# A change to a kernel

A Trainium2 kernel in raw Bass. Each change is traced through the code before it is run; then its result is given, and at the end why.

## The inputs

From the reference program:

~~~python
D_MODEL = 1024
BATCH = 1
SEQ = 1024
DEPTH = 1
MLA_HEADS = 8
QK_NOPE = 64
QK_ROPE = 32
V_HEAD = 64
Q_LORA = 256
KV_LORA = 128
ROPE_THETA = 10000.0
Q_BLOCK = 128
MLA_WIDTH = MLA_HEADS * V_HEAD
RWKV_HEADS = 8
RWKV_HEAD = 64
RWKV_WIDTH = RWKV_HEADS * RWKV_HEAD
DECAY_LORA = 64
A_LORA = 64
GATE_LORA = 128
GN_EPS = 64e-5
N_BRANCHES = 2
MIX_WIDTH = MLA_WIDTH + RWKV_WIDTH
FFN_HIDDEN = 2816
CONV_WIDTH = 3
NORM_EPS = 1e-6
MLA_COLS = Q_LORA + KV_LORA + QK_ROPE
RWKV_COLS = 3 * RWKV_WIDTH + A_LORA + 2 * DECAY_LORA + 2 * GATE_LORA
GATE_COLS = N_BRANCHES * D_MODEL
IN_COLS = MLA_COLS + RWKV_COLS + GATE_COLS
N_MIXERS = 4
D_FF = 4 * D_MODEL
RMS_EPS = 1e-6
CONV_KERNEL = 31
SHORT_CONV = 3
FOX_HEADS = 16
FOX_HEAD_DIM = D_MODEL // FOX_HEADS
GLA_HEADS = 4
GLA_DK = D_MODEL // 2
GLA_DV = D_MODEL
GLA_DK_HEAD = GLA_DK // GLA_HEADS
GLA_DV_HEAD = GLA_DV // GLA_HEADS
GLA_GATE_RANK = 16
GLA_TAU = 16.0
GLA_CHUNK = 64
_drawn_inputs = setup_inputs
def setup_inputs(seed=0):
    out = dict(first_inputs(seed))
    for name, value in second_inputs(seed + 1).items():
        if name != "x":
            out[name + "_2"] = value
    return out
def setup_inputs(seed=0):
    import zlib
    import numpy as np
    out = dict(_drawn_inputs(seed))
    spreads = {}
    factors = {'b_gate': 3.178,
     'q_a_norm_g': 8.0,
     'kv_a_norm_g': 8.0,
     'qn_norm_g': 8.0,
     'qr_norm_g': 8.0,
     'kn_norm_g': 8.0,
     'kr_norm_g': 8.0,
     'w2': 64.0,
     'a0': 14.144,
     'ln_x_b': 30.069,
     'ffn_conv_b': 19.98,
     'a_b_in_2': 67.212,
     'a_conv_b_2': 59.531,
     'a_ln_b_2': 86.914,
     'a_b_out_2': 60.801,
     'a2': 3.703,
     'k_k': 24.317,
     'k_a': 8.0,
     'r_k': 4.833,
     'ln_x_g': 8.0,
     'norm_ffn_g': 5.502,
     'mix_norm_2': 26.4,
     'mlp_norm_2': 3.738,
     'a_ln_g_2': 32.294}
    for name, (base, spread) in spreads.items():
        noise = np.random.default_rng([zlib.crc32(name.encode()), seed]).standard_normal(out[name].shape)
        drawn = base * np.exp(spread * noise) if base else spread * noise
        out[name] = __import__('jax').numpy.asarray(drawn.astype(out[name].dtype))
    for name, factor in factors.items():
        out[name] = (out[name] * factor).astype(out[name].dtype)
    return out
~~~

## The kernel

This version passes the check below. Parts that the changes do not touch are left out, as marked.

~~~python
import math
import numpy as np
import concourse.bass as bass
from concourse import mybir
F32 = mybir.dt.float32
F32R = mybir.dt.float32r
I32 = mybir.dt.int32
OP = mybir.AluOpType
AF = mybir.ActivationFunctionType
AX = mybir.AxisListType.X
S = 1024
KB = 1024
KAPPA = math.exp(-0.5)
VC = {}
def _vcols():
    at = 0
# ... lines 17 to 25 left out
CC = {}
def _ccols():
    at = 0
# ... lines 29 to 40 left out
    c[:, CC["id64"]:CC["id64"] + 64] = np.tile(np.eye(64), (2, 1))
# ... lines 42 to 75 left out
TILES = (0, 7, 1, 6, 2, 5, 3, 4)
ATT = 0.49
# ... lines 78 to 80 left out
    def up(self, *key):
        self.n += 1
        if self.fixed:
            assert self.value[key] == self.n, (self.sem.name, key)
        else:
            assert key not in self.value, (self.sem.name, key)
            self.value[key] = self.n
        return self.sem, 1
    def by(self, *key):
        return self.sem, self.value[key] if self.fixed else 1
# ... lines 91 to 94 left out
class Landings:
    def __init__(self, nc, name, n):
        self.sems, self.value, self.k, self.fixed = [nc.alloc_semaphore(f"{name}{i}") for i in range(n)], {}, 0, False
    def up(self, *key):
        i, self.k = self.k, self.k + 1
        at = (self.sems[i % len(self.sems)], 16 * (i // len(self.sems) + 1))
        if self.fixed:
            assert self.value[key][1] == at[1], key
        else:
            assert key not in self.value, key
            self.value[key] = at
        return at[0], 16
    def before(self):
        return [(self.sems[self.k % len(self.sems)], 16 * (self.k // len(self.sems)))] if self.k >= len(self.sems) else []
    def by(self, *key):
        return self.value[key] if self.fixed else (self.sems[0], 16)
# ... lines 111 to 119 left out
        self.aps, self.free, self.k, self.at = aps, [[] for _ in aps], 0, {}
    def take(self, key, *empties):
        i, self.k = self.k % len(self.aps), self.k + 1
        before, self.free[i], self.at[key] = self.free[i], list(empties), i
        return self.aps[i], [sig.by(*k) for sig, *k in before]
    def bank(self, *key):
        return self.aps[self.at.get(key, 0)]
# ... lines 127 to 129 left out
    def then_inc(self, sem, n):
        pass
    def wait_ge(self, sem, n):
        pass
# ... lines 134 to 137 left out
def build(nc, A, out):
    base = -(-nc.sbuf_base // 64) * 64
    def sb(name, kb, shape, dt=F32):
        return nc.alloc_sbuf_tensor_at(name, shape, dt, offset=base + int(kb * 1024))
# ... lines 142 to 155 left out
    ps = nc.alloc_psum_tensor("ps", [128, 4096], F32)
    bank = [ps[:, 512 * i:512 * (i + 1)] for i in range(8)]
# ... lines 158 to 167 left out
    def K(name, n, o=0):
        return cc[:, CC[name] + o:CC[name] + o + n]
    def vec(name, i=0, p0=0, p1=128):
        return vc[p0:p1, VC[name] + i:VC[name] + i + 1]
    ident, ones = K("ident", 128), K("ones", 128)
# ... lines 173 to 579 left out
        for m, src in enumerate((QN, KN)):
# ... lines 581 to 740 left out
    NF = 10
    rwf = dram("rwf", [8, 128, NF * 512])
# ... lines 743 to 745 left out
    t_pre, v_pre, a_pre, g_pre, d_f = signals("t_pre"), signals("v_pre"), signals("a_pre"), signals("g_pre"), landings("d_f", 8)
    LO = (("a", 0, 128, 0, 0), ("yf", 0, 128, 0, 4), ("yb", 0, 64, 1, 1), ("gf", 0, 128, 2, 2), ("gb", 0, 128, 3, 3))
    def row(name):
# ... lines 749 to 756 left out
    def pre_pe(e):
        empty = {"r": (a_pre, "r"), "k": (v_pre, "k"), "v": (a_pre, "v"), "a": (v_pre, "a0"), "yf": (v_pre, "w0f"),
# ... lines 759 to 827 left out
    def pre_pool(e):
        for n in range(8):
# ... lines 830 to 840 left out
            e.tensor_tensor(f[:, 5, :], w[:, 6, :], row("ln_b"), OP.add).then_inc(*g_pre.up(n, "bonus"))
            e.wait_ge(*g_pre.by(n, "bonus"))
            e.wait_ge(*a_pre.by(n, "wb"))
            e.dma_start(rwf[TILES[n]], f[:, :, :].rearrange("p f c -> p (f c)")).then_inc(*d_f.up(n))
# ... lines 845 to 849 left out
    L2 = [[sb(f"L2{d}{i}", ((164, 170), (148, 176))[d][i], [128, 3, 512]) for i in range(2)] for d in range(2)]
    wring = banks(bank[0:4])
    t_w, v_w, a_w, g_w = ([signals(f"{x}_w{d}") for d in range(2)] for x in "tvag")
    d_l, d_n, d_ob = ([landings(f"{x}{d}", n) for d in range(2)] for x, n in (("d_l", 4), ("d_n", 9), ("d_ob", 1)))
    d_lng = landings("d_lng", 1)
    v_ini = signals("v_ini")
    class Way:
        def __init__(x, d, kb, kx, ky, kz):
            x.sghi = sb(f"sghi{d}", kb + 0, [128, 512], F32R)
            x.sglo = sb(f"sglo{d}", kb + 2, [128, 512], F32R)
# ... lines 860 to 895 stand in the diff
            return ap.rearrange("p (g s b) -> p g s b", s=2, b=b_)[:, :, s, :]
        return ap.rearrange("p h (g s b) -> p h g s b", s=2, b=b_)[:, :, :, s, :]
    def packed(ap, lev):
        return ap[:, 0:256].rearrange("p (h g b) -> p h g b", h=8, b=1 << lev)
    def wfields(d, s):
# ... lines 901 to 917 stand in the diff
            e.wait_ge(*t_w[d].by(s - 1, "D"))
# ... lines 919 to 933 stand in the diff
            b1 = wtake(e, d, s, "cum1", (a, s, "E3"))
            b2 = wtake(e, d, s, "D", (a, s, "eD"))
            for n, ap in enumerate((b0, b1)):
                e.matmul(ap, trir[:, 2 * d + n, :], x.sghi[:, :], start=True, stop=False)
                m = e.matmul(ap, trir[:, 2 * d + n, :], x.sglo[:, :], start=False, stop=True)
            m.then_inc(*t.up(s, "cum"))
# ... lines 940 to 997 stand in the diff
                ap = wtake(e, d, s, "X4", (v, s, "X", 4))
                for i in range(8):
                    for cc_ in range(2):
                        m = e.matmul(ap[cols(cc_), 32 * i:32 * (i + 1)], x.XT[cols(cc_), i, :],
                                     part(Y[cols(cc_), i, :], lev, d), start=True, stop=True)
                m.then_inc(*t.up(s, "X4"))
            ap = wtake(e, d, s, ("XT", lev), (v, s, "XT", lev))
            for i in range(8):
                for cc_ in range(2):
# ... lines 1007 to 1133 stand in the diff
            if s:
                e.wait_ge(*d_n[d].by(s - 1, "st"))
# ... lines 1136 to 1156 stand in the diff
            e.wait_ge(*t.by(s, "Y", lev))
# ... lines 1158 to 1165 stand in the diff
                e.tensor_tensor(Xs, packed(wring.bank(d, s, "X4"), lev), Xs, OP.add).then_inc(*v.up(s, "X", 4))
# ... lines 1167 to 1237 stand in the diff
            e.tensor_tensor(x.Os[:, :], x.Os[:, :], lng[:, :], OP.mult).then_inc(*g.up(s, "Oln"))
            e.wait_ge(*g.by(s, "Oln"))
            e.wait_ge(*d_l[d].by(s, "v"))
            e.wait_ge(*d_l[d].by(s, "g"))
            e.tensor_tensor(x.Os[:, :], x.Os[:, :], bon, OP.add).then_inc(*g.up(s, "Ob"))
            e.wait_ge(*g.by(s, "Ob"))
            e.tensor_tensor(x.Os[:, :], x.Os[:, :], gd, OP.mult).then_inc(*g.up(s, "Og"))
            e.wait_ge(*g.by(s, "Og"))
# ... lines 1246 to 1254 stand in the diff
            e.wait_ge(*d_n[d].by(s, "st"))
            e.wait_ge(*t_w[d].by(s, "SC", 1))
# ... lines 1257 to 1262 stand in the diff
    Vh = [sb(f"Vh{i}", 32 + 2 * i, [128, 8, 64]) for i in range(2)]
    Oh = [sb(f"Oh{i}", 36 + 2 * i, [64, 512]) for i in range(2)]
    st_m = sb("st_m", 40, [128, 64])
# ... lines 1266 to 1274 left out
    def vh_sp(e, h):
        if h >= 2:
            e.wait_ge(*t_at.by("O", 8 * h - 9))
        e.dma_start(Vh[h % 2][:, :, :], vds[:, :, 64 * h:64 * (h + 1)]).then_inc(*d_vh.up(h))
    def pt_pe(e, u, half):
# ... lines 1280 to 1330 left out
    def att_act(e, u, c):
# ... lines 1332 to 1345 left out
        elif u and u % 2 == 0:
# ... lines 1347 to 1349 left out
            e.wait_ge(*t_at.by("O", w))
            if k >= 2 and g % 2 == 0:
                e.wait_ge(*d_oa.by(k - 2))
            e.activation(Oh[k % 2][:, 256 * (g % 2):256 * (g % 2) + 256], bank[7][0:64, 0:256], AF.Copy).then_inc(*a_at.up("O", w))
    def att_pool(e, u, c):
        if c == 1 and u and u % 4 == 0:
# ... lines 1356 to 1358 left out
            e.wait_ge(*a_at.by("O", w))
            e.dma_start(oas[h // 2, 64 * (h % 2):64 * (h % 2) + 64, 512 * (g // 2):512 * (g // 2) + 512],
                        Oh[k % 2][:, :]).then_inc(*d_oa.up(k))
    def att_sp(e, u, c):
        if c == 0 and u < 64 and u >= 8:
            h, j = u // 8, u % 8
            if j == 1 and h < 7:
# ... lines 1366 to 1393 stand in the diff
        e.wait_ge(*a_pre.all())
        e.wait_ge(*g_pre.all())
    def stored(e):
        for w in d_f.all():
            e.wait_ge(*w)
    def scan_pe(e):
        e.wait_ge(*v_pre.all())
        e.wait_ge(*a_pre.all())
        e.wait_ge(*v_ini.by("S", 1))
        scan(e, w_pe, att_pe)
    def scan_dve(e):
# ... lines 1405 to 1411 stand in the diff
        stored(e)
        scan(e, w_act, att_act)
# ... lines 1414 to 1416 left out
        scan(e, w_pool, att_pool)
    def scan_sp(e):
# ... lines 1419 to 1426 stand in the diff
            qk_sp(e, h)
            vh_sp(e, h)
        scan(e, w_sp, att_sp)
    def scan_over(e):
        for d in range(2):
            e.wait_ge(*t_w[d].all())
            e.wait_ge(*v_w[d].all())
            e.wait_ge(*a_w[d].all())
            e.wait_ge(*g_w[d].all())
            for w in d_ob[d].all():
# ... lines 1437 to 1534 left out
    def mix_pe(e):
# ... lines 1536 to 1546 left out
        for n in range(8):
# ... lines 1548 to 1550 left out
            W, c0_, c1_ = weights(p, 8), 128 * (n % 2), 128 * (n % 2) + 128
# ... lines 1552 to 1569 left out
        for (p, n0), key, empty in zip(names, tiles, empties):
# ... lines 1571 to 1605 left out
    def down_pe(e, p, t, v, b):
        panel_pe(e, p)
        W = weights(p, 2)
# ... lines 1609 to 1620 left out
    def ffn_pe(e):
        for blk in range(11):
            for k in range(2):
# ... lines 1624 to 1626 left out
                W = weights(p, 8)
# ... lines 1628 to 1698 left out
    Y = sb("Yc", 152, [128, 8, S])
# ... lines 1700 to 1705 left out
    NV_ = 31 - NPE
# ... lines 1707 to 1717 left out
    def conv_pe(e):
        for ch in range(8):
            p = PIX[f"ci{ch}"]
            panel_pe(e, p)
            W = weights(p, 8)
# ... lines 1723 to 1779 left out
    def conv_act(e):
        e.wait_ge(*v_h.by(2, "lo", 7))
        n = 0
        for ch in range(8):
# ... lines 1784 to 1787 left out
            if ch == 7:
                for k in range(NPE):
                    if k >= 2:
                        e.wait_ge(*t_cv.by("taps", 7, k - 2))
                    e.activation(dl[k % 2][:, :], ident, AF.Copy,
                                 scale=vec("a_conv_w", 31 * 7 + NV_ + k)).then_inc(*a_cv.up("dg", 7, k))
# ... lines 1794 to 1798 left out
            for q in range(1, NV_):
# ... lines 1800 to 1802 left out
                e.activation(pp[q % 2][:, :], u[:, CUT + q:S + q], AF.Copy,
                             scale=vec("a_conv_w", 31 * ch + q)).then_inc(*a_cv.up("tap", ch, q))
            panels_after(panel_act, e, PIX[f"ci{ch}"])
            if ch < 7:
                for k in range(NPE):
                    if ch:
                        e.wait_ge(*t_cv.by("taps", ch - 1, k))
                    e.activation(dg[k][:, :], ident, AF.Copy,
                                 scale=vec("a_conv_w", 31 * ch + NV_ + k)).then_inc(*a_cv.up("dg", ch, k))
# ... lines 1812 to 1843 left out
                e.tensor_tensor(Y[:, ch, :], Y[:, ch, :], mrs, OP.subtract).then_inc(*v_ln.up("Y", ch))
# ... lines 1845 to 1848 left out
            e.tensor_scalar(mrs[:, hs(h)], ring.bank("var", h), 1.0 / KB, 1e-6, OP.mult, OP.add).then_inc(*v_ln.up("var", h))
# ... lines 1850 to 1862 left out
            e.tensor_tensor(Y[:, ch, :], Y[:, ch, :], mrs, OP.subtract).then_inc(*g_ln.up("Y", ch))
# ... lines 1864 to 2089 left out
    def cols(name, i, v):
        V[:v.shape[0], VC[name] + i] = v
# ... lines 2092 to 2129 left out
    R = wi[:, 416:2400]
# ... lines 2131 to 2183 left out
~~~

## The check

Each version is built for the chip and then run in the instruction-level simulator with its race detector on. The run must end, and the outputs must be finite and agree with the reference within bounds. A version can fail by a data race, a semaphore race, a deadlock, NaN or inf, wrong values, a read of memory that it has not written, or a refusal by the build. The simulator fills memory that was never written with NaN and refuses most reads of bytes that still belong to an earlier tile.

## Change 1, to the kernel above

~~~diff
--- before.py
+++ after.py
@@ -860,36 +860,41 @@
             x.BT = sb(f"BT{d}", kb + 4, [128, 4, 128])
             x.KT = sb(f"KT{d}", kb + 6, [128, 4, 128])
             x.Dn = sb(f"Dn{d}", kb + 0, [128, 2048])
+            x.X = sb(f"X{d}", kb + 0, [128, 8, 64])
+            x.Y = sb(f"Y{d}", kb + 2, [128, 8, 64])
             x.E1 = sb(f"E1{d}", kb + 8, [128, 512])
             x.E2 = sb(f"E2{d}", kb + 10, [128, 512])
+            x.WU = sb(f"WU{d}", kb + 8, [128, 8, 2, 64])
             x.E3 = sb(f"E3{d}", kb + 12, [128, 512])
-            x.At = sb(f"At{d}", kb + 14, [128, 512])
-            x.Rt = sb(f"Rt{d}", kb + 16, [128, 512])
-            x.Bt = sb(f"Bt{d}", kb + 18, [128, 512])
-            x.Kt = sb(f"Kt{d}", kb + 20, [128, 512])
-            x.AR = sb(f"AR{d}", kb + 22, [128, 4, 2, 128])
-            x.SC = sb(f"SC{d}", kb + 26, [128, 8, 4, 64])
-            x.X = sb(f"X{d}", kx, [128, 8, 64])
-            x.XT = sb(f"XT{d}", kx + 2, [128, 8, 64])
-            x.Y = sb(f"Y{d}", kx + 4, [128, 8, 64])
-            x.WT = sb(f"WT{d}", kx + 6, [128, 2, 4, 64])
-            x.DMm = sb(f"DMm{d}", ky, [128, 2, 4, 128])
-            x.Sb = sb(f"Sb{d}", ky + 4, [128, 4, 128])
-            x.Os = sb(f"Os{d}", ky + 6, [128, 512])
+            x.SC = sb(f"SC{d}", kb + 14, [128, 4, 5, 2, 64])
+            x.AP = sb(f"AP{d}", kb + 24, [128, 4, 2, 128])
+            x.AR = sb(f"AR{d}", kb + 28, [128, 4, 2, 192])
+            x.Rt = sb(f"Rt{d}", kx, [128, 512])
+            x.Kt = sb(f"Kt{d}", kx + 2, [128, 512])
+            x.RG = sb(f"RG{d}", kx + 4, [128, 2, 4, 128])
+            x.XT = sb(f"XT{d}", ky, [128, 8, 64])
+            x.H = sb(f"H{d}", ky + 2, [128, 2, 4, 64])
+            x.Os = sb(f"Os{d}", ky + 4, [128, 512])
+            x.St = [sb(f"St{d}{i}", ky + 6 + i, [128, 4, 64]) for i in range(2)]
             x.sc = sb(f"sc{d}", kz, [128, 64])
             x.Nc = sb(f"Nc{d}", kz + 0.25, [128, 8, 16])
             x.Xc = sb(f"Xc{d}", kz + 0.75, [128, 8, 16])
             x.pr = sb(f"pr{d}", kz + 1.25, [128, 8, 16])
-            x.PVs = x.E2[:, :].rearrange("p (h c) -> p h c", h=8)
             x.Y2 = x.E3[:, :].rearrange("p (h c) -> p h c", h=8)
-            x.Us = x.E3
+            x.At = x.AP[:, :, 0, :]
+            x.Bt = x.SC[:, :, 4, :, :].rearrange("t p h c -> t p (h c)")
     D = [Way(0, 42, 76, 84, 92), Way(1, 93.75, 154, 186, 162)]
-    HH = [(e, p) for e in range(2) for p in range(4)]
-    NP_ = 16
+    HH = [(h, p) for p in range(4) for h in range(2)]
+    KA, KR, BA, BR = range(4)
+    ROWS_OF = {"row0": range(1, 6), "row1": range(6, 10), "row2": range(10, 13), "row3": range(13, 16)}
     def tile_of(d, s):
         return s if d == 0 else 7 - s
     def cols(n):
         return slice(64 * n, 64 * (n + 1))
+    def head(h, p):
+        return slice(128 * p + 64 * h, 128 * p + 64 * h + 64)
+    def pairs(x):
+        return x.rearrange("t (p c) -> t p c", p=4)
     def part(ap, lev, s):
         b_ = 1 << lev
         if len(ap.shape) == 2:
@@ -901,17 +906,9 @@
         r_, k_, kk, b_, sg = (L1[d][:, i, :] for i in range(5))
         v_, bon, gd = (L2[d][s % 2][:, i, :] for i in range(3))
         return r_, k_, kk, b_, sg, v_, bon, gd
-    def load_sp(e, d, s):
-        if s >= 8:
-            return
+    def load1_sp(e, d, s):
         j = tile_of(d, s)
-        if s >= 2:
-            e.wait_ge(*g_w[d].by(s - 2, "Og"))
-            e.wait_ge(*t_w[d].by(s - 2, "O", 1))
         e.wait_ge(*d_f.by(TILES.index(j)))
-        o = L2[d][s % 2]
-        e.dma_start(o[:, 0:2, :].rearrange("p f c -> p (f c)"), rwf[j][:, 4 * 512:6 * 512]).then_inc(*d_l[d].up(s, "v"))
-        e.dma_start(o[:, 2, :], rwf[j][:, (7 + 2 * d) * 512:(8 + 2 * d) * 512]).then_inc(*d_l[d].up(s, "g"))
         if s:
             e.wait_ge(*v_w[d].by(s - 1, "Bt"))
             e.wait_ge(*g_w[d].by(s - 1, "Kt"))
@@ -919,15 +916,24 @@
         o = L1[d]
         e.dma_start(o[:, 0:4, :].rearrange("p f c -> p (f c)"), rwf[j][:, 0:4 * 512]).then_inc(*d_l[d].up(s, "r"))
         e.dma_start(o[:, 4, :], rwf[j][:, (6 + 2 * d) * 512:(7 + 2 * d) * 512]).then_inc(*d_l[d].up(s, "sg"))
+    def load2_sp(e, d, s):
+        j = tile_of(d, s)
+        e.wait_ge(*d_f.by(TILES.index(j)))
+        if s >= 2:
+            e.wait_ge(*g_w[d].by(s - 2, "Og"))
+            e.wait_ge(*t_w[d].by(s - 2, "H"))
+        o = L2[d][s % 2]
+        e.dma_start(o[:, 0:2, :].rearrange("p f c -> p (f c)"), rwf[j][:, 4 * 512:6 * 512]).then_inc(*d_l[d].up(s, "v"))
+        e.dma_start(o[:, 2, :], rwf[j][:, (7 + 2 * d) * 512:(8 + 2 * d) * 512]).then_inc(*d_l[d].up(s, "g"))
     def wtake(e, d, s, name, *empties):
         ap, waits = wring.take((d, s, name), *empties)
         for w in waits:
             e.wait_ge(*w)
         return ap
     def w_pe(e, d, s, c):
-        x, t, v, a = D[d], t_w[d], v_w[d], a_w[d]
+        x, t, v, a, g = D[d], t_w[d], v_w[d], a_w[d], g_w[d]
         r_, k_, kk, b_, sg, v_, bon, gd = wfields(d, s)
-        if c == 1:
+        if c == "cum":
             e.wait_ge(*v.by(s, "sglo"))
             e.wait_ge(*d_l[d].by(s, "r"))
             b0 = wtake(e, d, s, "cum0", (a, s, "E2"))
@@ -940,58 +946,60 @@
             for p in range(4):
                 m = e.matmul(b2[:, 2 * p:2 * p + 2], sg[:, 128 * p:128 * (p + 1)], K("ones2", 2), start=True, stop=True)
             m.then_inc(*t.up(s, "D"))
-        if c == 2:
-            for n, (name, src, sig) in enumerate((("At", x.At, v), ("Bt", x.Bt, v), ("Rt", x.Rt, g_w[d]), ("Kt", x.Kt, g_w[d]))):
-                ap = wtake(e, d, s, name, (a, s, name + "T") if n % 2 == 0 else (v, s, name + "T"))
+        if c == "turn":
+            for name, sig, empty in (("At", v, a), ("Bt", v, v), ("Rt", g, a), ("Kt", g, v)):
+                ap = wtake(e, d, s, name, (empty, s, name + "T"))
                 e.wait_ge(*sig.by(s, name))
                 for p in range(4):
-                    m = e.transpose(ap[:, 128 * p:128 * (p + 1)], src[:, 128 * p:128 * (p + 1)], ident)
+                    src = {"At": x.AP[:, p, 0, :], "Bt": x.SC[:, p, 4, :, :].rearrange("t h c -> t (h c)"), "Rt": x.Rt[:, 128 * p:128 * (p + 1)],
+                           "Kt": x.Kt[:, 128 * p:128 * (p + 1)]}[name]
+                    m = e.transpose(ap[:, 128 * p:128 * (p + 1)], src, ident)
                 m.then_inc(*t.up(s, name))
-        if c == 3:
+        if c == "scores":
             e.wait_ge(*a.by(s, "RtT"))
             e.wait_ge(*v.by(s, "KtT"))
             for half in range(2):
-                bb = [wtake(e, d, s, ("SC", half, q), (v, s, "SC", half, q)) for q in range(2)]
-                for cc_ in range(2):
-                    for q in range(2):
-                        p = 2 * half + q
-                        for w, y in ((x.BT, 0), (x.KT, 128)):
+                bb = [wtake(e, d, s, ("SC", half, h), (v, s, "SC", half, h)) for h in range(2)]
+                for q in range(2):
+                    p = 2 * half + q
+                    for w, y in ((x.KT, 0), (x.BT, 128)):
+                        for cc_ in range(2):
                             for h in range(2):
                                 m = e.matmul(bb[h][cols(cc_), 256 * q + y:256 * q + y + 128], w[cols(h), p, cols(cc_)],
-                                             x.AR[cols(h), p, cc_, :], start=True, stop=True)
+                                             x.AR[cols(h), p, cc_, 0:128], start=True, stop=True)
                 m.then_inc(*t.up(s, "SC", half))
-        if c == 4:
+        if c == "PV":
             e.wait_ge(*v.by(s, "SC", 1, 1))
             ap = wtake(e, d, s, "PV", (a, s, "PV"))
             e.wait_ge(*d_l[d].by(s, "v"))
             e.wait_ge(*d_l[d].by(s, "g"))
-            for cc_ in range(2):
-                for i, (h, p) in enumerate(HH):
-                    m = e.matmul(ap[cols(cc_), 64 * i:64 * (i + 1)], x.SC[cols(cc_), i, 2, :],
-                                 v_[cols(cc_), 128 * p + 64 * h:128 * p + 64 * h + 64], start=True, stop=True)
+            for i, (h, p) in enumerate(HH):
+                for cc_ in range(2):
+                    m = e.matmul(ap[cols(cc_), 64 * i:64 * (i + 1)], x.SC[cols(cc_), p, KA, h, :], v_[cols(cc_), head(h, p)],
+                                 start=True, stop=True)
             m.then_inc(*t.up(s, "PV"))
-        if c == 7:
-            e.wait_ge(*g_w[d].by(s, "XT"))
+        if c == "X":
+            e.wait_ge(*g.by(s, "XT"))
             ap = wtake(e, d, s, "X", (a, s, "X"))
             for i in range(8):
                 for cc_ in range(2):
                     m = e.matmul(ap[cols(cc_), 64 * i:64 * (i + 1)], x.XT[cols(cc_), i, :], K("id64", 64)[cols(cc_), :],
                                  start=True, stop=True)
             m.then_inc(*t.up(s, "X"))
-        if c in (8, 10):
-            lev = 4 if c == 8 else 5
-            if c == 8:
+        if c in ("Y4", "Y5"):
+            lev = int(c[1])
+            if lev == 4:
                 e.wait_ge(*a.by(s, "X"))
             else:
                 e.wait_ge(*v.by(s, "XT", 4))
             ap = wtake(e, d, s, ("Y", lev), (v, s, "Y", lev))
-            for i in range(8):
+            for i, (h, p) in enumerate(HH):
                 for cc_ in range(2):
-                    m = e.matmul(ap[cols(cc_), 32 * i:32 * (i + 1)], x.SC[cols(cc_), i, 0, :],
+                    m = e.matmul(ap[cols(cc_), 32 * i:32 * (i + 1)], x.SC[cols(cc_), p, BA, h, :],
                                  part(x.X[cols(cc_), i, :], lev, d), start=True, stop=True)
             m.then_inc(*t.up(s, "Y", lev))
-        if c in (9, 11):
-            lev = 4 if c == 9 else 5
+        if c in ("X4", "X5"):
+            lev = int(c[1])
             Y = (x.Y, x.Y2)[lev % 2]
             e.wait_ge(*v.by(s, "Y", lev))
             if lev < 5:
@@ -1007,127 +1015,154 @@
                     m = e.matmul(ap[cols(cc_), 32 * i:32 * (i + 1)], Y[cols(cc_), i, :],
                                  part(x.XT[cols(cc_), i, :], lev, 1 - d), start=True, stop=True)
             m.then_inc(*t.up(s, "XT", lev))
-        if c == 12:
+        if c == "WU":
             e.wait_ge(*v.by(s, "XT", 5))
-            bb = [wtake(e, d, s, ("W", n), (a, s, "W", n)) for n in range(2)]
+            e.wait_ge(*a.by(s, "PV"))
+            bb = [wtake(e, d, s, ("WU", n), ((a, v)[n], s, "WU", n)) for n in range(2)]
+            for n in range(2):
+                for i in range(4):
+                    for cc_ in range(2):
+                        m = e.matmul(bb[n][cols(cc_), 128 * i:128 * (i + 1)], x.XT[cols(cc_), 4 * n + i, :],
+                                     x.AP[cols(cc_), 2 * n + i // 2, :, cols(i % 2)], start=True, stop=True)
+                m.then_inc(*t.up(s, "WU", n))
+        if c == "RG":
+            e.wait_ge(*a.by(s, "WU", 0))
+            e.wait_ge(*v.by(s, "WU", 1))
+            bb = [wtake(e, d, s, ("RG", n), (v, s, "RG", n)) for n in range(2)]
+            for p in range(4):
+                for h in range(2):
+                    for cc_ in range(2):
+                        m = e.matmul(bb[cc_][cols(h), 128 * p:128 * (p + 1)], x.WU[cols(cc_), 2 * p + h, 0, :],
+                                     x.SC[cols(cc_), p, BR:BR + 2, h, :], start=True, stop=True)
+            m.then_inc(*t.up(s, "RG"))
+        if c == "OH":
+            Ob = wtake(e, d, s, "Oi", (a, s, "Oi"))
+            Hb = [wtake(e, d, s, ("H", n), (a, s, "H", n)) for n in range(2)]
             for i, (h, p) in enumerate(HH):
                 for cc_ in range(2):
-                    m = e.matmul(bb[cc_][cols(h), 64 * p:64 * (p + 1)], x.At[cols(cc_), 128 * p + 64 * h:128 * p + 64 * h + 64],
-                                 x.XT[cols(cc_), i, :], start=True, stop=True)
-            m.then_inc(*t.up(s, "W"))
-        if c in (13, 14):
-            n = c - 13
+                    e.matmul(Ob[cols(cc_), head(h, p)], x.SC[cols(cc_), p, KR, h, :], v_[cols(cc_), head(h, p)],
+                             start=i == 0, stop=False, skip_group_check=True)
+            for p in range(4):
+                for cc_ in range(2):
+                    for h in range(2):
+                        e.matmul(Hb[cc_][cols(h), 64 * p:64 * (p + 1)], x.Kt[cols(cc_), head(h, p)],
+                                 v_[cols(cc_), head(h, p)], start=p == 0, stop=False, skip_group_check=True)
+            for i, (h, p) in enumerate(HH):
+                for cc_ in range(2):
+                    m = e.matmul(Ob[cols(cc_), head(h, p)], x.SC[cols(cc_), p, BR, h, :], x.WU[cols(cc_), i, 1, :],
+                                 start=False, stop=i == 7, skip_group_check=True)
+            m.then_inc(*t.up(s, "Oi"))
+            for p in range(4):
+                for cc_ in range(2):
+                    for h in range(2):
+                        m = e.matmul(Hb[cc_][cols(h), 64 * p:64 * (p + 1)], x.SC[cols(cc_), p, 4, h, :],
+                                     x.WU[cols(cc_), 2 * p + h, 1, :], start=False, stop=p == 3, skip_group_check=True)
+            m.then_inc(*t.up(s, "H"))
+        if c in ("S0", "S1"):
+            n = int(c[1])
             cc_ = n if d == 0 else 1 - n
-            q = cols(cc_)
             if n == 0:
-                e.wait_ge(*a.by(s, "PV"))
-                e.wait_ge(*a.by(s, "W", 1))
-            ap = wtake(e, d, s, ("U", n), (v, s, "U", n))
-            for i, (h, p) in enumerate(HH):
-                e.matmul(ap[q, 128 * p + 64 * h:128 * p + 64 * h + 64], x.XT[q, i, :], x.PVs[q, i, :], start=i == 0,
-                         stop=False, skip_group_check=True)
+                e.wait_ge(*v.by(s, "RG", 1))
             if s or n:
-                e.wait_ge(*(v.by(s, "S", n - 1) if n else v.by(s - 1, "S", 1)))
+                e.wait_ge(*(v.by(s, "S", 0) if n else v.by(s - 1, "S", 1)))
             else:
                 e.wait_ge(*v_ini.by("S", d))
+            ap = wtake(e, d, s, ("S", n), (v, s, "O", n, 0))
             for p in range(4):
-                m = e.matmul(ap[q, 128 * p:128 * (p + 1)], x.WT[:, cc_, p, :], x.Sb[:, p, :], start=False, stop=p == 3,
-                             skip_group_check=True)
-            m.then_inc(*t.up(s, "U", n))
-            Ob = wtake(e, d, s, ("O", n), (a, s, "O", n))
+                for h in range(2):
+                    m = e.matmul(ap[cols(h), 64 * p:64 * (p + 1)], x.RG[cols(h), cc_, p, 64:128], x.St[n][cols(h), p, :],
+                                 start=True, stop=True)
+            m.then_inc(*t.up(s, "S", n))
+            other = wtake(e, d, s, ("O", n), (v, s, "O", n, 1))
             for p in range(4):
-                m = e.matmul(Ob[q, 128 * p:128 * (p + 1)], x.AR[:, p, cc_, 64:128], x.Sb[:, p, :], start=p == 0, stop=False,
-                             skip_group_check=True)
-            m.then_inc(*t.up(s, "R", n))
-            for i, (h, p) in enumerate(HH):
-                f = slice(128 * p + 64 * h, 128 * p + 64 * h + 64)
-                e.matmul(Ob[q, f], x.SC[q, i, 3, :], v_[q, f], start=False, stop=False, skip_group_check=True)
-            ap = wtake(e, d, s, ("S", n), (v, s, "S+", n))
-            for p in range(4):
-                f = slice(128 * p, 128 * (p + 1))
-                e.matmul(ap[:, f], x.Kt[q, f], v_[q, f], start=p == 0, stop=False, skip_group_check=True)
-            e.wait_ge(*v.by(s, "U", n))
-            for p in range(4):
-                f = slice(128 * p, 128 * (p + 1))
-                m = e.matmul(ap[:, f], x.Bt[q, f], x.Us[q, f], start=False, stop=p == 3, skip_group_check=True)
-            m.then_inc(*t.up(s, "S", n))
-            for i, (h, p) in enumerate(HH):
-                f = slice(128 * p + 64 * h, 128 * p + 64 * h + 64)
-                m = e.matmul(Ob[q, f], x.SC[q, i, 1, :], x.Us[q, f], start=False, stop=i == 7, skip_group_check=True)
+                for h in range(2):
+                    o = ap[cols(cc_), 256 + 64 * p:256 + 64 * (p + 1)] if h == cc_ else other[cols(cc_), 64 * p:64 * (p + 1)]
+                    m = e.matmul(o, x.RG[cols(h), cc_, p, 0:64], x.St[n][cols(h), p, :], start=True, stop=True)
             m.then_inc(*t.up(s, "O", n))
     def w_act(e, d, s, c):
         x, t, a = D[d], t_w[d], a_w[d]
         r_, k_, kk, b_, sg, v_, bon, gd = wfields(d, s)
-        if c == 0:
+        if c == "split":
             e.wait_ge(*d_l[d].by(s, "r"))
             e.wait_ge(*d_l[d].by(s, "sg"))
             if s:
-                e.wait_ge(*v_w[d].by(s - 1, "row", 15))
+                e.wait_ge(*t.by(s - 1, "Y", 5))
             e.activation(x.sghi[:, :], sg, AF.Copy).then_inc(*a.up(s, "sghi"))
-        if c == 1:
+        if c == "cum":
             e.wait_ge(*t.by(s, "cum"))
             if s:
-                e.wait_ge(*v_w[d].by(s - 1, "var"))
-                e.wait_ge(*g_w[d].by(s - 1, "DM", 1))
-                e.wait_ge(*t.by(s - 1, "O", 1))
+                e.wait_ge(*t.by(s - 1, "H"))
             e.activation(x.E1[:, :], wring.bank(d, s, "cum0"), AF.Exp, scale=-KAPPA).then_inc(*a.up(s, "E1"))
             e.activation(x.E2[:, :], wring.bank(d, s, "cum0"), AF.Exp, scale=KAPPA).then_inc(*a.up(s, "E2"))
             e.activation(x.E3[:, :], wring.bank(d, s, "cum1"), AF.Exp, scale=-KAPPA).then_inc(*a.up(s, "E3"))
             e.wait_ge(*t.by(s, "D"))
-            e.activation(x.sc[:, 0:8], wring.bank(d, s, "D")[:, 0:8], AF.Exp, scale=-KAPPA).then_inc(*a.up(s, "eD"))
-        if c == 2:
+            if s >= 2:
+                e.wait_ge(*v_w[d].by(s - 2, "S", 1))
+            e.activation(x.sc[:, 8 * (s % 2):8 * (s % 2) + 8], wring.bank(d, s, "D")[:, 0:8], AF.Exp,
+                         scale=-KAPPA).then_inc(*a.up(s, "eD"))
+        if c == "turn":
             for n, name in ((0, "At"), (1, "Rt")):
                 e.wait_ge(*t.by(s, name))
-                if s and n == 0:
-                    e.wait_ge(*t.by(s - 1, "O", 1))
+                if s and n == 1:
+                    e.wait_ge(*v_w[d].by(s - 1, "RG", 1))
                 e.activation(x.AR[:, :, :, 64 * n:64 * n + 64],
                              wring.bank(d, s, name).rearrange("q (p c t) -> q p c t", p=4, c=2),
                              AF.Copy).then_inc(*a.up(s, name + "T"))
-        if c == 4:
+        if c == "PV":
             e.wait_ge(*t.by(s, "PV"))
-            e.wait_ge(*g_w[d].by(s, "Kt"))
-            e.activation(x.PVs[:, :, :].rearrange("p h c -> p (h c)"), wring.bank(d, s, "PV"), AF.Copy).then_inc(*a.up(s, "PV"))
-        if c == 7:
+            e.activation(x.AP[:, :, 1, :], pairs(wring.bank(d, s, "PV")),
+                         AF.Copy).then_inc(*a.up(s, "PV"))
+        if c == "X":
             e.wait_ge(*t.by(s, "X"))
             e.activation(x.X[:, :, :].rearrange("p h t -> p (h t)"), wring.bank(d, s, "X"), AF.Copy).then_inc(*a.up(s, "X"))
-        if c == 12:
-            e.wait_ge(*t.by(s, "W"))
+        if c == "WU":
+            e.wait_ge(*t.by(s, "WU", 0))
+            e.wait_ge(*(v_w[d].by(s - 1, "sum2") if s else v_w[d].by(s, "Nc0")))
+            e.activation(x.WU[:, 0:4, :, :].rearrange("p h m c -> p (h m c)"), wring.bank(d, s, ("WU", 0)),
+                         AF.Copy).then_inc(*a.up(s, "WU", 0))
+        if c == "OH":
+            e.wait_ge(*t.by(s, "Oi"))
+            if s:
+                e.wait_ge(*d_ob[d].by(s - 1))
+            e.activation(x.Os[:, :], wring.bank(d, s, "Oi"), AF.Copy).then_inc(*a.up(s, "Oi"))
+            e.wait_ge(*t.by(s, "H"))
+            if s:
+                e.wait_ge(*v_w[d].by(s - 1, "S+", 1))
             for n in range(2):
-                e.activation(x.WT[:, n, :, :].rearrange("q p t -> q (p t)"), wring.bank(d, s, ("W", n))[:, 0:256],
-                             AF.Copy).then_inc(*a.up(s, "W", n))
-        if c in (13, 14):
-            n = c - 13
-            q = cols(n if d == 0 else 1 - n)
-            e.wait_ge(*t.by(s, "O", n))
-            if s and n == 0:
-                e.wait_ge(*d_ob[d].by(s - 1))
-            e.activation(x.Os[q, :], wring.bank(d, s, ("O", n))[q, :], AF.Copy).then_inc(*a.up(s, "O", n))
-        if c == 15:
+                e.activation(x.H[:, n, :, :].rearrange("p q c -> p (q c)"), wring.bank(d, s, ("H", n))[:, 0:256],
+                             AF.Copy).then_inc(*a.up(s, "H", n))
+        if c == "post1":
             e.wait_ge(*v_w[d].by(s, "O-mu"))
+            e.wait_ge(*(v_w[d].by(s + 1, "Nc0") if s < 7 else t.by(s, "H")))
             e.activation(x.E1[:, :], x.Os[:, :], AF.Square).then_inc(*a.up(s, "O2"))
     def w_dve(e, d, s, c):
         x, t, v, a, g = D[d], t_w[d], v_w[d], a_w[d], g_w[d]
         r_, k_, kk, b_, sg, v_, bon, gd = wfields(d, s)
         sc = x.sc
-        if c == 0:
+        if c == "split":
             e.wait_ge(*a.by(s, "sghi"))
             e.tensor_tensor(x.sglo[:, :], sg, x.sghi[:, :].bitcast(F32), OP.subtract).then_inc(*v.up(s, "sglo"))
-        if c == 2:
+        if c == "mul":
             e.wait_ge(*a.by(s, "E3"))
-            e.scalar_tensor_tensor(out=x.At[:, :], in0=kk, scalar=-1.0, in1=x.E3[:, :], op0=OP.mult,
+            e.scalar_tensor_tensor(out=x.At, in0=pairs(kk), scalar=-1.0, in1=pairs(x.E3[:, :]), op0=OP.mult,
                                    op1=OP.mult).then_inc(*v.up(s, "At"))
-            e.tensor_tensor(x.Bt[:, :], b_, x.E2[:, :], OP.mult).then_inc(*v.up(s, "Bt"))
+            if s:
+                e.wait_ge(*t.by(s - 1, "H"))
+            e.tensor_tensor(x.Bt, pairs(b_), pairs(x.E2[:, :]), OP.mult).then_inc(*v.up(s, "Bt"))
+        if c == "turn":
             for name, dst in (("Bt", x.BT), ("Kt", x.KT)):
                 e.wait_ge(*t.by(s, name))
                 e.tensor_copy(dst[:, :, :].rearrange("q p t -> q (p t)"), wring.bank(d, s, name)).then_inc(*v.up(s, name + "T"))
-        if c == 3:
+        if c == "scores":
             for half in range(2):
                 e.wait_ge(*t.by(s, "SC", half))
                 for h in range(2):
-                    e.tensor_tensor(x.SC[:, 4 * h + 2 * half:4 * h + 2 * half + 2, :, :].rearrange("p h m t -> p h (m t)"),
-                                    wring.bank(d, s, ("SC", half, h)).rearrange("p (h m) -> p h m", h=2),
-                                    K("smask", 256, 256 * d)[:, None, :].broadcast_to([128, 2, 256]),
+                    e.tensor_tensor(x.SC[:, 2 * half:2 * half + 2, 0:4, h, :],
+                                    wring.bank(d, s, ("SC", half, h)).rearrange("p (q m t) -> p q m t", q=2, m=4),
+                                    K("smask", 256, 256 * d).rearrange("p (m t) -> p m t", m=4)[:, None, :, :]
+                                    .broadcast_to([128, 2, 4, 64]),
                                     OP.mult).then_inc(*v.up(s, "SC", half, h))
+        if c == "Nc":
             e1v = x.E1[:, :].rearrange("p (h t) -> p h t", h=8)
             id16 = K("id16", 16)[:, None, :].broadcast_to([128, 8, 16])
             e.wait_ge(*g.by(s, "bm"))
@@ -1136,21 +1171,23 @@
             e.tensor_reduce(x.Nc[:, :, :], e1v.rearrange("p h (b t) -> p h t b", b=4), AX, OP.add).then_inc(*v.up(s, "Nc0"))
             e.wait_ge(*v.by(s, "Nc0"))
             e.tensor_tensor(x.Nc[:, :, :], x.Nc[:, :, :], id16, OP.add).then_inc(*v.up(s, "Nc"))
+            if s:
+                e.wait_ge(*g.by(s - 1, "XT"))
             e.tensor_copy(x.Xc[:, :, :], id16).then_inc(*v.up(s, "Xc"))
-        if c in (5, 6):
+        if c in ROWS_OF:
             Dv = x.Dn[:, :].rearrange("p (u h t) -> p h u t", u=16, h=8)
-            if c == 5:
+            if c == "row0":
                 for q in range(8):
                     e.wait_ge(*d_n[d].by(s, q))
                 e.wait_ge(*v.by(s, "Xc"))
-            for n in range(1, 9) if c == 5 else range(9, 16):
+            for n in ROWS_OF[c]:
                 y, u = (n, slice(0, n + 1)) if d == 0 else (15 - n, slice(15 - n, 16))
                 e.tensor_tensor(x.pr[:, :, 0:n + 1], x.Xc[:, :, u], Dv[:, :, u, y], OP.mult).then_inc(*v.up(s, "prod", n))
                 e.wait_ge(*v.by(s, "prod", n))
                 e.tensor_reduce(x.Xc[:, :, y:y + 1], x.pr[:, :, 0:n + 1], AX, OP.add).then_inc(*v.up(s, "row", n))
                 e.wait_ge(*v.by(s, "row", n))
-        if c in (8, 10):
-            lev = 4 if c == 8 else 5
+        if c in ("Y4", "Y5"):
+            lev = int(c[1])
             Y = (x.Y, x.Y2)[lev % 2]
             m = part(K("lmask", 64, 64 * (2 * d + lev - 4)), lev, d)
             m = m[:, None, :, :].broadcast_to([128, 8, 32 >> lev, 1 << lev])
@@ -1158,8 +1195,8 @@
             e.wait_ge(*g.by(s, "Y0", lev))
             e.tensor_tensor(part(Y[:, :, :], lev, d), packed(wring.bank(d, s, ("Y", lev)), lev), m,
                             OP.mult).then_inc(*v.up(s, "Y", lev))
-        if c in (9, 11):
-            lev = 4 if c == 9 else 5
+        if c in ("X4", "X5"):
+            lev = int(c[1])
             if lev < 5:
                 Xs = part(x.X[:, :, :], lev, d)
                 e.wait_ge(*t.by(s, "X4"))
@@ -1167,71 +1204,76 @@
             Xs = part(x.XT[:, :, :], lev, 1 - d)
             e.wait_ge(*t.by(s, "XT", lev))
             e.tensor_tensor(Xs, packed(wring.bank(d, s, ("XT", lev)), lev), Xs, OP.add).then_inc(*v.up(s, "XT", lev))
-        if c in (13, 14):
-            n = c - 13
+        if c == "WU":
+            e.wait_ge(*t.by(s, "WU", 1))
+            e.wait_ge(*g.by(s, "Kt"))
+            e.tensor_copy(x.WU[:, 4:8, :, :].rearrange("p h m c -> p (h m c)"),
+                          wring.bank(d, s, ("WU", 1))).then_inc(*v.up(s, "WU", 1))
+        if c == "RG":
+            e.wait_ge(*t.by(s, "RG"))
+            for n in range(2):
+                e.tensor_tensor(x.RG[:, n, :, :], wring.bank(d, s, ("RG", n)).rearrange("q (p t) -> q p t", p=4),
+                                x.AR[:, :, n, 64:192], OP.add).then_inc(*v.up(s, "RG", n))
+        if c in ("S0", "S1"):
+            n = int(c[1])
             cc_ = n if d == 0 else 1 - n
             q = cols(cc_)
-            e.wait_ge(*t.by(s, "U", n))
-            e.tensor_copy(x.Us[q, :], wring.bank(d, s, ("U", n))[q, :]).then_inc(*v.up(s, "U", n))
+            dm = sc[:, 8 * (s % 2):8 * (s % 2) + 8].rearrange("p (q c) -> p q c", q=4)[:, :, cc_:cc_ + 1]
             e.wait_ge(*t.by(s, "S", n))
-            e.tensor_tensor(x.Sb[:, :, :], wring.bank(d, s, ("S", n)).rearrange("q (p c) -> q p c", p=4), x.Sb[:, :, :],
-                            OP.add).then_inc(*v.up(s, "S+", n))
+            e.wait_ge(*a.by(s, "H", 1))
+            e.tensor_tensor(x.St[1 - n][:, :, :], wring.bank(d, s, ("S", n))[:, 0:256].rearrange("q (p c) -> q p c", p=4),
+                            x.H[:, cc_, :, :], OP.add).then_inc(*v.up(s, "S+", n))
             e.wait_ge(*v.by(s, "S+", n))
-            if n == 0:
-                e.wait_ge(*g.by(s, "DM", 1))
-            e.tensor_tensor(x.Sb[:, :, :], x.Sb[:, :, :], x.DMm[:, cc_, :, :], OP.mult).then_inc(*v.up(s, "S", n))
-        if c == 15:
-            e.wait_ge(*a.by(s, "O", 1))
+            e.tensor_tensor(x.St[1 - n][:, :, :], x.St[1 - n][:, :, :], dm.broadcast_to([128, 4, 64]),
+                            OP.mult).then_inc(*v.up(s, "S", n))
+            e.wait_ge(*t.by(s, "O", n))
+            Ov = x.Os[:, :].rearrange("t (p h c) -> t p h c", p=4, h=2)
+            for k, (h, o) in enumerate(((cc_, wring.bank(d, s, ("S", n))[:, 256:512]),
+                                        (1 - cc_, wring.bank(d, s, ("O", n))[:, 0:256]))):
+                e.tensor_tensor(Ov[q, :, h, :], o[q, :].rearrange("t (p c) -> t p c", p=4), Ov[q, :, h, :],
+                                OP.add).then_inc(*v.up(s, "O", n, k))
+        if c == "post1":
+            e.wait_ge(*v.by(s, "O", 1, 1))
             e.tensor_reduce(sc[:, 16:24], heads(x.Os[:, :]), AX, OP.add).then_inc(*v.up(s, "sum"))
             e.wait_ge(*v.by(s, "sum"))
             e.tensor_scalar(sc[:, 16:24], sc[:, 16:24], 1.0 / 64, None, OP.mult).then_inc(*v.up(s, "mu"))
             e.wait_ge(*v.by(s, "mu"))
             e.tensor_tensor(heads(x.Os[:, :]), heads(x.Os[:, :]), over(sc[:, 16:24]), OP.subtract).then_inc(*v.up(s, "O-mu"))
+        if c == "post2":
             e.wait_ge(*a.by(s, "O2"))
             e.tensor_reduce(sc[:, 24:32], heads(x.E1[:, :]), AX, OP.add).then_inc(*v.up(s, "sum2"))
             e.wait_ge(*v.by(s, "sum2"))
             e.tensor_scalar(sc[:, 24:32], sc[:, 24:32], 1.0 / 64, 64e-5, OP.mult, OP.add).then_inc(*v.up(s, "var"))
-        if c == 16:
+        if c == "post3":
             e.wait_ge(*g.by(s, "rstd"))
             e.tensor_tensor(heads(x.Os[:, :]), heads(x.Os[:, :]), over(sc[:, 32:40]), OP.mult).then_inc(*v.up(s, "On"))
     def w_pool(e, d, s, c):
         x, t, v, a, g = D[d], t_w[d], v_w[d], a_w[d], g_w[d]
         r_, k_, kk, b_, sg, v_, bon, gd = wfields(d, s)
-        if c == 2:
+        if c == "mul":
             e.wait_ge(*a.by(s, "E2"))
             e.tensor_tensor(x.Rt[:, :], r_, x.E1[:, :], OP.mult).then_inc(*g.up(s, "Rt"))
             e.tensor_tensor(x.Kt[:, :], k_, x.E2[:, :], OP.mult).then_inc(*g.up(s, "Kt"))
-            e.wait_ge(*a.by(s, "eD"))
-            if s:
-                e.wait_ge(*v.by(s - 1, "S", 1))
-            dm = x.sc[:, 0:8].rearrange("p (q c) -> p q c", q=4)
-            for n in range(2):
-                e.tensor_tensor(x.DMm[:, n, :, :], K("bd", 128)[:, None, :].broadcast_to([128, 4, 128]),
-                                dm[:, :, n:n + 1].broadcast_to([128, 4, 128]), OP.mult).then_inc(*g.up(s, "DM", n))
-        if c == 3:
+        if c == "PV":
             e.wait_ge(*v.by(s, "SC", 1, 1))
             e.wait_ge(*g.by(s, "Rt"))
-            e.tensor_tensor(x.E1[:, :].rearrange("p (h t) -> p h t", h=8), x.SC[:, :, 0, :],
-                            K("bm", 64)[:, None, :].broadcast_to([128, 8, 64]), OP.mult).then_inc(*g.up(s, "bm"))
-        if c == 6:
+            e.tensor_tensor(x.E1[:, :].rearrange("t (p h c) -> t p h c", p=4, h=2), x.SC[:, :, BA, :, :],
+                            K("bm", 64)[:, None, None, :].broadcast_to([128, 4, 2, 64]), OP.mult).then_inc(*g.up(s, "bm"))
+        if c == "spread":
             e.wait_ge(*v.by(s, "row", 15))
             if s:
-                e.wait_ge(*t.by(s - 1, "O", 1))
+                e.wait_ge(*t.by(s - 1, "WU", 1))
             e.tensor_tensor(x.XT[:, :, :].rearrange("p h (b t) -> p h b t", b=4),
                             x.Xc[:, :, None, :].broadcast_to([128, 8, 4, 16]),
                             K("bm", 64).rearrange("p (b t) -> p b t", b=4)[:, None, :, :].broadcast_to([128, 8, 4, 16]),
                             OP.mult).then_inc(*g.up(s, "XT"))
-        if c in (8, 10):
-            lev = 4 if c == 8 else 5
-            if lev == 4 and s:
-                e.wait_ge(*t.by(s - 1, "XT", 4))
-            if lev == 5:
-                e.wait_ge(*v.by(s, "At"))
-            e.memset((x.Y, x.Y2)[lev % 2][:, :, :], 0.0).then_inc(*g.up(s, "Y0", lev))
-        if c == 15:
+            e.memset(x.Y[:, :, :], 0.0).then_inc(*g.up(s, "Y0", 4))
+            e.wait_ge(*v.by(s, "At"))
+            e.memset(x.Y2[:, :, :], 0.0).then_inc(*g.up(s, "Y0", 5))
+        if c == "post2":
             e.wait_ge(*v.by(s, "var"))
             e.tensor_tensor(x.sc[:, 32:40], x.sc[:, 24:32], K("mhalf", 8), OP.pow).then_inc(*g.up(s, "rstd"))
-        if c == 16:
+        if c == "post3":
             e.wait_ge(*v.by(s, "On"))
             if s == 0:
                 e.wait_ge(*d_lng.by())
@@ -1246,9 +1288,9 @@
             e.dma_start(obs[d, tile_of(d, s)], x.Os[:, :]).then_inc(*d_ob[d].up(s))
     def w_sp(e, d, s, c):
         x = D[d]
-        if c == 2:
-            load_sp(e, d, s + 1)
-        if c == 3:
+        if c == "turn" and s < 7:
+            load1_sp(e, d, s + 1)
+        if c == "Nc":
             nb = nbs[d, s % 2]
             e.wait_ge(*v_w[d].by(s, "Nc"))
             e.dma_start(nb, x.Nc[:, :, :].rearrange("p h t -> p (h t)")).then_inc(*d_n[d].up(s, "st"))
@@ -1257,6 +1299,8 @@
             for q in range(8):
                 e.dma_start(x.Dn[16 * q:16 * (q + 1), :], nb[16 * q:16 * (q + 1), :].rearrange("u f -> (u f)")[None, :]
                             .broadcast_to([16, 2048])).then_inc(*d_n[d].up(s, q))
+        if c == "row3" and s < 7:
+            load2_sp(e, d, s + 1)
     qk = [sb(f"qk{i}", 8 * i, [96, 2, S]) for i in range(2)]
     Pb = [sb(f"Pb{i}", 16 + 4 * i, [128, S]) for i in range(2)]
     PT = sb("PT", 24, [128, 8, 256])
@@ -1366,28 +1410,37 @@
                 qk_sp(e, h + 1)
             if j == 3 and h < 7:
                 vh_sp(e, h + 1)
+    BEFORE = ("split", "cum", "mul", "turn", "scores", "PV", "Nc")
+    BETWEEN = ("S0", "S1", "post1", "row0", "post2", "row1", "post3", "row2", "row3")
+    AFTER = ("spread", "X", "Y4", "X4", "Y5", "X5", "WU", "RG", "OH")
+    LATER, UNITS = 12, 130
+    def way_calls():
+        made = []
+        for s in range(9):
+            for c in BEFORE + BETWEEN + AFTER:
+                late = c in ("S0", "S1", "post1", "post2", "post3")
+                if late and s:
+                    made.append((s - 1, c))
+                if not late and s < 8:
+                    made.append((s, c))
+        return made
     def slots():
-        made, credit, at = [], 0.0, 0
-        for call in range(8 * NP_ + 1):
+        calls = way_calls()
+        n, made, at = len(calls) + LATER, [], 0
+        for k in range(n):
             for d in range(2):
-                made.append((d, call))
-                credit += ATT
-                while credit >= 1:
-                    credit -= 1
-                    made.append((2, at))
-                    at += 1
-        return made + [(2, i) for i in range(at, 130)]
+                if 0 <= k - LATER * d < len(calls):
+                    made.append((d, *calls[k - LATER * d]))
+            while at < UNITS * (k + 1) // n:
+                made.append((2, at // 2, at % 2))
+                at += 1
+        return made
     def scan(e, w_, a_):
-        for who, call in slots():
+        for who, s, c in slots():
             if who == 2:
-                if call < 130:
-                    a_(e, call // 2, call % 2)
+                a_(e, s, c)
             else:
-                s, c = divmod(call, NP_)
-                if c == 0 and s:
-                    w_(e, who, s - 1, NP_)
-                if s < 8:
-                    w_(e, who, s, c)
+                w_(e, who, s, c)
     def pre_over(e):
         e.wait_ge(*t_pre.all())
         e.wait_ge(*v_pre.all())
@@ -1405,7 +1458,8 @@
         pre_over(e)
         stored(e)
         for d in range(2):
-            e.memset(D[d].Sb[:, :, :], 0.0).then_inc(*v_ini.up("S", d))
+            e.tensor_copy(D[d].AR[:, :, :, 128:192], K("id64", 64)[:, None, None, :].broadcast_to([128, 4, 2, 64]))
+            e.memset(D[d].St[0][:, :, :], 0.0).then_inc(*v_ini.up("S", d))
         scan(e, w_dve, att_dve)
     def scan_act(e):
         pre_over(e)
@@ -1419,8 +1473,9 @@
         e.wait_ge(*g_pre.all())
         e.wait_ge(*t_pre.all())
         e.dma_start(lng[:, :], A["rows"][6:7, :].broadcast_to([128, 512])).then_inc(*d_lng.up())
-        load_sp(e, 0, 0)
-        load_sp(e, 1, 0)
+        for d in range(2):
+            load2_sp(e, d, 0)
+            load1_sp(e, d, 0)
         pre_over(e)
         stored(e)
         for h in range(2):
~~~

### Trace

1. Hunks in order.
- Way: X and Y move to kb+0 and kb+2, over sghi, sglo and Dn. WU lies at kb+8..12, over E1 and E2. SC, AP, AR, Rt, Kt, RG, XT, H, Os and St[0..1] get new places, some of them new shapes. At and Bt become views of AP and SC.
- Loads: load_sp splits into load1_sp and load2_sp.
- w_pe: named stages, with new WU, RG, OH, S0 and S1, all on the 4-bank wring.
- w_act, w_dve, w_pool: matching stages; DMm is removed; sc[:,0:16] alternates by s%2.
- w_sp: load1 at "turn", load2 at "row3".
- Schedule: late stages of s-1 sit in the middle of s; way 1 lags by 12 calls.
- Init: id64 is copied into AR[...,128:192]; St[0] is zeroed.

2. Space in KiB. SC is 2560 floats, 10 KiB, at kb+14..24. AP takes 24..28 and AR, at 1536 floats, takes 28..34. Way 0 ends at 76 = kx; before it ended at 26+8 = 34, the same. kx: 2+2+4 = 8. ky: 2+2+2+1+1 = 8. Way 1 covers 93.75..127.75, 154..162 and 186..194. The footprint is unchanged.

3. Call order for one way in step s: split, cum, mul, turn, scores, PV, Nc, S0(s-1), S1(s-1), post1(s-1), row0, post2(s-1), row1, post3(s-1), row2, row3, spread, X, Y4, X4, Y5, X5, WU, RG, OH.

4. Region kb+0..8 holds sghi/sglo and BT/KT first, then Dn, then X/Y.
- Split(s) waits t(s-1,"Y",5), the last PE reader of X; Y's readers in X4 come earlier, and matmuls complete in program order.
- The Dn DMAs wait v Nc and t SC 1.
- memset Y follows `v.by(s,"row",15)`. The ACT write of X follows t X, g XT and row 15.
- The BT write of s+1 follows t Bt(s+1), long after the rows of s. Each handover has its wait.

5. E1 and WU. Who writes E1 between cum(s) and WU(s)?
- bm(s) waits g Rt. Nc0(s) reads it.
- ACT post1(s-1) waits `v.by(s+1,"Nc0")` in its own index, then writes the Square.
- post2 reads it ("sum2"), and ACT WU(s) waits `v.by(s-1,"sum2")`.
- cum(s+1) overwrites after t(s,"H"), the last WU reader.
- The DVE half over E2 waits g Kt and follows Bt through intermediate waits.
- For s=7, post1 waits t H. The chain is complete.

6. Os.
- ACT OH(s) waits d_ob(s-1), issued in post3(s-1), earlier in order.
- DVE S0(s) waits a H 1, which comes after a Oi on the same counter.
- S0 and S1 update opposite partition halves q; k=0 and k=1 touch different h columns.
- post1 waits O,1,1, which covers the rest.

7. St, RG, H and sc.
- DVE S0 writes St[1], last read by PE O(s-1,1). It waits t(s,S,0), which is later on PE.
- S1 writes St[0] after t(s,S,1), issued after O(s,0).
- DVE RG(s+1) writes after t RG(s+1), later than S1(s).
- H(s) waits S+(s-1,1). eD(s) waits v(s-2,S,1), and its reader waits a H 1, later on ACT.
- AR's Rt part waits v(s-1,RG,1). Its At part follows t At(s), later than scores(s-1).
- The AR identity copy precedes the memset that raises v_ini. DVE RG reads it only after many waited DVE operations. All of these are ordered.

8. Kt, Rt and AP.
- Pool mul(s) waits a E2(s), issued after t(s-1,H), the last reader of Kt.
- At(s) waits a E3, behind the same wait, which covers PE WU(s-1).
- Bt waits t H explicitly.
- In OH, PE reads SC and v_ after the waits made in PV, and WU after the waits made in RG. Both are inherited on the PE queue.

9. Landings d_l has 4 semaphores. The init order is now v, g, r, sg (k=0..3), then r, sg, v, g (k=4..7). So r(1) shares sem 0 with v(0), waited at 16, and sg(1) shares sem 1 with g(0). Is PE's wait on v(0) ordered before r(1) is issued?
- load1(1) waits v Bt(0), g Kt(0) and t D(0), all in cum/mul.
- PE waits d_l v(0) at "PV", later than those. So r(1) is issued while v(0) may be in flight, and the wait at 16 can be met by increments of r(1).
- The Trainium skill, page "DMA: Bandwidth & Descriptors", describes this: with two DMAs in flight on one semaphore the count can fill early.

10. Does a line close it? scan_sp runs `stored(e)`, which waits on d_f only, and no `d_l.before()` call appears in load1_sp. SP's other waits before turn(0) are pre_over and the attention waits on PE.
- Way 0's turn(0) is call 3. Nothing before it has observed v(0) landing: the first wait on it is PE PV(0), call 5.
- The passing version ran v, g, r, sg every step, so each key reused its own semaphore. v(1) was issued at c==2 of step 0, with the s>=2 waits skipped, while PE first waited v(0) at c==4. That looks like the same pattern, so the old order needs checking.
- There v(1) was issued ahead of the Bt wait, with even less ordering, on sem 0 beside v(0). The check accepted that arrangement for same-queue DMAs.
- The new form is more ordered: r(1) follows Bt(0), which follows the landings of r(0) and sg(0), issued after v(0) and g(0). That is no strict completion proof, so a residual risk stays.
- Later trips: r(2) at k=8 uses sem 0 after r(1), whose landing Bt(1) implies. v(2) at k=10 uses sem 2 after v(1); it is issued at row3(1), with Og(0) and H(0) waits. SP's Nc(1) waits v Nc(1), which follows bm(1) and scores, and neither of these waits for v(1). This is the same residual form.

11. PSUM ring, 4 banks shared by two ways. Each take waits on the empties of the take four back, which must be issued earlier in the global order.
- turn takes 4, emptied in the same call. scores takes 4 and waits before each half, with half 0 released independently.
- OH takes 3 up front; its predecessors are emptied by earlier calls. In S, the empties O,n,0 and O,n,1 fall in the same call. No cycle appears.
- Row tiles: in S, rows h write partitions h (different quadrants). For O, h==cc_ goes to ap and the other goes to `other`. RG, H and scores give each row tile its own bank.
- Ob and Hb use start only on the first matmul per quadrant pair, with disjoint columns, which is the idiom the Trainium skill, page "PSUM — Partial Sum Buffer", permits.
- DVE reads ap[:,0:256] after t S while PE still writes ap[q,256:512]: the O matmuls are issued right after S, with only the wait for `other`'s bank. DVE "S+" waits `t.by(s,"S",n)` and a H 1, long met. It reads all 128 partitions of that bank while the h==cc_ matmuls write quadrants of cols(cc_) in the same bank.
- The wait on t O comes only after S+ and S. The same page states that disjoint columns of one bank and quadrant still collide. Nothing orders the two.

12. Values. The swap of KT/BT agrees with KA, KR, BA, BR, but smask is not altered in the diff. With the old order, slots 0,1 were B and slots 2,3 were K, with A then R inside each. The A/R pattern is the same in both halves unless the signs differ, and those lines are left out.

13. Weighing. The unordered PE write and DVE read of the ("S",n) bank occurs at S0(0) on every schedule and ranks first. The d_l sharing and the mask are only possible faults. The forecast is a PSUM bank conflict.

Verdict before the run: it fails with a data race (chance of passing: 22 in 100).

### Result

The version failed with a data race.

~~~text
PsumBankConflict: PSUM bank conflict (core 0): DVE READ(ps) and the earlier PE WRITE(ps) both use PSUM bank 1, partitions 0-31, and nothing orders them: the earlier instruction is PE instruction #2955 and engine DVE is only synchronized with PE instructions through #2948.
Prior Instruction I-3636 :  PE Matmult out=[dt.float32@ps_set+960:[[4096, 64], [1, 64]]] in=[dt.float32@St00_133_set+192:[[256, 64], [1, 64]], dt.float32@RG0_129_set+384:[[1024, 64], [1, 64]]] start_tensor_calc=True stop_tensor_calc=True tile_size=(64, 64) tile_position=(0, 0) 
Current Instruction I-20325 : DVE TensorTensor wait:S[a_w0]>=13 out=[dt.float32@St01_134_set:[[256, 128], [1, 256]]] in=[dt.float32@ps_set+512:[[4096, 128], [1, 256]], dt.float32@H0_131_set:[[512, 128], [1, 256]]] op=AluOpType.add  update:S[v_w0]++1
~~~

## Trying a fix

Step 11 found it. PE #2948 closes the eight S matmuls; #2955 is the last O matmul, writing ps+960 = 512 + 256 + 192 in bank 1. The S+ add, reading that bank at ps+512, must wait for `t.by(s, "O", n)`.

~~~diff
--- before.py
+++ after.py
@@ -1220,5 +1220,5 @@
             q = cols(cc_)
             dm = sc[:, 8 * (s % 2):8 * (s % 2) + 8].rearrange("p (q c) -> p q c", q=4)[:, :, cc_:cc_ + 1]
-            e.wait_ge(*t.by(s, "S", n))
+            e.wait_ge(*t.by(s, "O", n))
             e.wait_ge(*a.by(s, "H", 1))
             e.tensor_tensor(x.St[1 - n][:, :, :], wring.bank(d, s, ("S", n))[:, 0:256].rearrange("q (p c) -> q p c", p=4),
~~~

The O count follows every S and O matmul of the step, so both reads of the shared bank come after PE's writes. No cycle is added: PE's take of `other` waits on earlier calls only. The later wait on the same count is merely redundant. The `d_l` order, where r(1) shares a semaphore with v(0), and the left-out mask could still show a hidden fault; passing is somewhat likelier than not. Chance of passing: 64 in 100.

The patched version passed the check.

The pass confirms that the S+ add now follows PE's writes to its bank. The try miscounts one matmul: "the last O matmul" is the seventh of eight; it is the last into the shared bank in that call. It also says "of the step", but the O count of `n` follows only the matmuls up to the end of that one call, `S0` or `S1`; these include all that write the bank under that take. The patch cures the fault. PE could instead wait for S+ before its `h == cc_` matmuls (not run). The patched version was not run on a chip.

## Why change 1 failed

The rule comes from the Trainium skill, page "PSUM — Partial Sum Buffer": two engines on one bank and quadrant at the same time collide, even at disjoint columns.

The kernel before the change took separate banks for S and O, so waiting for the S matmuls alone was enough for the S+ read. By the same page, an overlap on a chip raises `PSUM_COLLISION` and can corrupt the read into `St` (not run).

The trace in hindsight. Step 11 decided it.

Step 10 is false for v(2): "This is the same residual form". `g_w[d].by(s - 2, "Og")` follows On(0), hence PE's O(0,1), issued after PV(1)'s waits on v(1) and g(1), so that reuse is ordered.

The patched version keeps r(1) sharing a semaphore with v(0). Step 9's "r(1) is issued while v(0) may be in flight" is false by the page that it names. The loads v(0), g(0), r(0) and sg(0) are issued in that order from SP, each over 128 partitions, so each runs on the same 16 engines, and a completion increment lands only after every earlier write of its engine. The full count of r(0), which Bt(0) follows, therefore shows that v(0) and g(0) have landed before r(1) and sg(1) are issued. Step 10's "That is no strict completion proof" is false for the same reason. It also leaves `smask` unchanged and agrees with the reference, which closes step 12's doubt.

Step 12 rested on left-out lines. Step 10's remark that SP has attention waits on PE before turn(0) is not borne out by the printed lines: `att_sp` does nothing for `u < 8`, `vh_sp` waits only for `h >= 2`, and `qk_sp` is left out.

To carry over. When a change packs a second matmul result into the spare columns of a PSUM bank, check that every VectorE or ScalarE access to that bank and quadrant is ordered with every matmul into them, whichever comes first, and not only with the one that wrote the columns it uses.
